# A change to a kernel

A Trainium2 kernel in raw Bass. Each change is traced through the code before it is run; then its result is given, and at the end why.

## The inputs

From the reference program:

~~~python
D_MODEL = 1024
BATCH = 1
SEQ = 1024
DEPTH = 1
SSD_EXPAND = 2
SSD_D_INNER = SSD_EXPAND * D_MODEL
SSD_HEAD_DIM = 64
SSD_N_HEADS = SSD_D_INNER // SSD_HEAD_DIM
SSD_N_GROUPS = 4
SSD_HEADS_PER_GROUP = SSD_N_HEADS // SSD_N_GROUPS
SSD_D_STATE = 128
SSD_CONV_WIDTH = 4
SSD_CHUNK = 128
SSD_CONV_DIM = SSD_D_INNER + 2 * SSD_N_GROUPS * SSD_D_STATE
ATTN_HEAD_DIM = 64
ATTN_N_HEADS = D_MODEL // ATTN_HEAD_DIM
ATTN_N_KV_HEADS = 4
ATTN_REP = ATTN_N_HEADS // ATTN_N_KV_HEADS
ATTN_WINDOW = 128
ATTN_WIDTH = ATTN_N_HEADS * ATTN_HEAD_DIM
KV_WIDTH = ATTN_N_KV_HEADS * ATTN_HEAD_DIM
ROPE_THETA = 10000.0
FFN_D_FF = 2816
FFN_CONV_WIDTH = 3
NORM_EPS = 1e-6
IN_SIZES = (SSD_D_INNER, SSD_CONV_DIM, SSD_N_HEADS, ATTN_WIDTH, KV_WIDTH, KV_WIDTH, D_MODEL, D_MODEL)
IN_PROJ_DIM = sum(IN_SIZES)
kernel_name = "hybrid_ssd_swa_sink_gated_convffn"
~~~

The reference program's inputs, by name, type and shape:

~~~text
x: float32 [1, 1024, 1024]
positions: int32 [1, 1024]
norm_mix_pre_w: float32 [1, 1024]
w_in: float32 [1, 1024, 8736]
ssd_conv_w: float32 [1, 4, 3072]
ssd_conv_b: float32 [1, 3072]
ssd_dt_bias: float32 [1, 32]
ssd_a_log: float32 [1, 32]
ssd_d: float32 [1, 32]
ssd_norm_w: float32 [1, 2048]
ssd_w_out: float32 [1, 2048, 1024]
attn_sinks: float32 [1, 16]
attn_w_out: float32 [1, 1024, 1024]
w_mix_out: float32 [1, 1024, 1024]
norm_mix_post_w: float32 [1, 1024]
norm_ffn_pre_w: float32 [1, 1024]
ffn_w_up: float32 [1, 1024, 5632]
ffn_conv_w: float32 [1, 3, 5632]
ffn_conv_b: float32 [1, 5632]
ffn_w_down: float32 [1, 2816, 1024]
norm_ffn_post_w: float32 [1, 1024]
~~~

## The kernel

This version passes the check below. Parts that the changes do not touch are left out, as marked.

~~~python
from contextlib import ExitStack
import concourse.bass as bass
from concourse import mybir
P = 128
SEQ = 1024
D = 1024
KT = D // P
NT = SEQ // P
HALF = 512
INNER = 2048
NH = 32
NG = 4
HPG = NH // NG
HD = 64
GW = HPG * HD
# ... lines 16 to 25 left out
FF = 2816
FT = FF // P
EPS = 1e-6
# ... lines 29 to 40 left out
AX = mybir.AxisListType.X
# ... lines 42 to 52 left out
def hybrid_block_kernel(nc, A, out):
# ... lines 54 to 64 left out
    with ExitStack() as whole:
        def hold(ctx, name, shape, dt=F32):
            return ctx.enter_context(nc.sbuf_tensor(name, shape, dt))
        ident = hold(whole, "ident", [P, P])
# ... lines 69 to 88 left out
class Stage:
# ... lines 90 to 98 left out
    def sb(self, name, shape, dt=F32):
        return self.ctx.enter_context(self.nc.sbuf_tensor(f"{self.tag}_{name}", shape, dt))
    def ps(self, name, shape):
        return self.ctx.enter_context(self.nc.psum_tensor(f"{self.tag}_{name}", shape, F32))
    def sem(self, name):
        self.used.append(self.nc.alloc_semaphore(name=f"{self.tag}_{name}"))
        return self.used[-1]
# ... lines 106 to 110 left out
    def __init__(self, eng, sem, base=0):
        self.eng, self.sem, self.n, self.base = eng, sem, 0, base
# ... lines 113 to 116 left out
    def wait(self, n=None):
        self.eng.wait_ge(self.sem, self.base + (self.n if n is None else n))
def matmul3(pe, dst, s_hi, s_lo, m_hi, m_lo, first, last):
    pe.matmul(dst, s_hi, m_hi, start=first, stop=False)
    pe.matmul(dst, s_hi, m_lo, start=False, stop=False)
    return pe.matmul(dst, s_lo, m_hi, start=False, stop=last)
# ... lines 123 to 131 left out
class Carry:
    def __init__(self, nc, ctx):
        def hold(name, shape, dt=F32):
            return ctx.enter_context(nc.sbuf_tensor(name, shape, dt))
# ... lines 136 to 143 left out
        self.ps = ctx.enter_context(nc.psum_tensor("ps_zg", [P, 2, HALF], F32))
# ... lines 145 to 147 left out
        at = 0
        def part(of, n, pattern, **sizes):
# ... lines 150 to 157 left out
        at = 0
# ... lines 159 to 170 left out
        def sem(name):
            self.used.append(nc.alloc_semaphore(name=f"carry_{name}"))
            return self.used[-1]
# ... lines 174 to 186 left out
def front(nc, A, rows_s, acs_s, feat_s, tok_s, ident, utri, band, ones, consts_done, u_hi, u_lo,
# ... lines 188 to 192 left out
    with Stage(nc, "fr") as s:
# ... lines 194 to 201 left out
        w_raw, w_hi, w_lo = carry.g_raw, carry.g_hi, carry.g_lo
        ps_a = s.ps("ps_a", [P, SEQ])
        ps = (ps_a[:], carry.ps[:].rearrange("p a n -> p (a n)"))
# ... lines 205 to 240 left out
        hi_done, lo_done, product_done, tap_done, conv_own, conv_done, silu_done, turned, t_out = (
# ... lines 242 to 353 left out
                def do(ins):
                    own.did(ins)
                    own.wait()
# ... lines 357 to 398 left out
        def _(act):
# ... lines 400 to 405 left out
            def root(t):
                act.wait_ge(v_ready, t + 1)
                own.did(act.activation(stat[:, t, 2:3], stat[:, t, 1:2], ACT.Ln))
                own.wait()
                act.activation(stat[:, t, 3:4], stat[:, t, 2:3], ACT.Exp, scale=-0.5).then_inc(r0_ready, 1)
            def split_rows(h):
# ... lines 412 to 415 left out
                act.activation(row_w(c, 0)[:, k:k + 4], carry.row_raw(h), ACT.Copy).then_inc(rw_hi_done, 1)
            def split_u(t):
                act.wait_ge(t_done, t + 1)
                act.activation(u_hi[:, :, t * P:(t + 1) * P], ps_t[:], ACT.Copy).then_inc(u_hi_done, 1)
            def split(i, j):
                f = 2 * i + j
                act.wait_ge(w_in[j], 16 * (i + 1))
                act.activation(w_hi[:, j], w_raw[:, j], ACT.Copy).then_inc(hi_done, 1)
# ... lines 424 to 437 left out
            def table_u():
                act.wait_ge(ins_in, 64)
                act.activation(a_neg[:], alog[:], ACT.Exp).then_inc(a_ready, 1)
                act.wait_ge(u_need, 1)
                act.activation(t3[:], t2[:], ACT.Exp).then_inc(u_ready, 1)
            def table_exps():
# ... lines 444 to 446 left out
                act.activation(cdecay[:], tot[:], ACT.Exp).then_inc(exps_done, 1)
            def table_sin():
                act.wait_ge(ang_ready, 1)
                act.activation(sin_t[:], ang[:], ACT.Sin)
                act.activation(cos_t[:], m_t[:], ACT.Sin, scale=-1.0, bias=half_pi[:]).then_inc(exps_done, 1)
# ... lines 452 to 490 left out
            act.activation(carry.g_hi[:, 0], carry.g_raw[:, 0], ACT.Copy).then_inc(carry.g_hi_done, 1)
# ... lines 492 to 494 left out
            for k in range(KT):
                q = k // 2
                act.wait_ge(carry.z_in[q % 2], 16 * (q // 2 + 1))
                act.activation(carry.z_hi[:, k], carry.z_raw(q)[:, k % 2], ACT.Copy).then_inc(carry.z_hi_done, 1)
            act.wait_ge(carry.seg_min, 1)
            act.activation(carry.a_row[:, 0], carry.a_row[:, 0], ACT.Exp).then_inc(carry.decays_done, 1)
        @block.vector
        def _(dve):
            own = Chain(dve, dve_own)
            def variance(t):
                dve.wait_ge(sq_done, t + 1)
                dve.tensor_scalar(stat[:, t, 1:2], stat[:, t, 0:1], 1.0 / D, EPS, ALU.mult, ALU.add).then_inc(v_ready, 1)
# ... lines 507 to 530 left out
            def split(i, j):
                f = 2 * i + j
                dve.wait_ge(hi_done, f + 1)
                dve.tensor_tensor(w_lo[:, j], w_raw[:, j], w_hi[:, j].bitcast(F32), ALU.subtract).then_inc(lo_done, 1)
# ... lines 535 to 545 left out
            def by_tokens(i, j, first):
# ... lines 547 to 550 left out
                dve.tensor_copy(xt[:, j], ps_t[:]).then_inc(t_out, 1)
            table = Chain(dve, table_own)
            def do(ins):
                table.did(ins)
                table.wait()
            def table_dt():
# ... lines 557 to 560 left out
                dve.scalar_tensor_tensor(t2[:], mx[:], -2.0, t1[:], ALU.mult, ALU.add).then_inc(u_need, 1)
# ... lines 562 to 662 left out
        def _(pe):
# ... lines 664 to 688 left out
            def turn(f, j, first):
# ... lines 690 to 692 left out
                else:
                    pe.wait_ge(t_out, f)
# ... lines 695 to 754 left out
def mixers(nc, A, rows_s, acs_s, feat_s, tok_s, gate_s, o_s, y_s, ident, utri, band, u_hi, u_lo,
           dt_v, acs, ea, decay, cdecay, cos_t, sin_t, carry):
    R2 = HD // 2
    with Stage(nc, "mx") as s:
# ... lines 759 to 768 left out
        kept = carry.raw[:, 0, 0:GW]
# ... lines 770 to 792 left out
        ps_d = s.ps("ps_d", [P, HALF])
        ps_e = s.ps("ps_e", [P, HALF])
        ps_f = s.ps("ps_f", [P, HALF])
# ... lines 796 to 819 left out
        def _(sp):
# ... lines 821 to 834 left out
            def load_z(g, q):
                place = carry.z_late[:, 2 * q - 4:2 * q - 2] if q >= 2 else carry.z_raw(q)
                sp.dma_start(place, A["w_z"][g, :, 2 * q:2 * q + 2]).then_inc(z_in[q % 2], 16)
# ... lines 838 to 880 left out
        def _(pool):
            def group(g, first, last):
                own = Chain(pool, pool_own, g * OWN)
                heads = slice(g * HPG, (g + 1) * HPG)
                def do(ins):
                    own.did(ins)
                    own.wait()
                def rotate(c):
# ... lines 889 to 898 left out
                    pool.tensor_tensor(qr[:, :, R2:HD], m1[:], m2[:], ALU.add).then_inc(rotated, 1)
# ... lines 900 to 904 left out
                for c in range(NT):
# ... lines 906 to 933 left out
                    pool.tensor_tensor(seg[:], (carry.a_row[:, 0] if opening else seg[:]),
                                       cbm[:].unsqueeze(1).to_broadcast([P, HPG, P]), ALU.mult).then_inc(mix_ready, 1)
# ... lines 936 to 952 left out
        def _(act):
            def split_o(k):
# ... lines 955 to 957 left out
                act.activation(carry.o_part(0, k), carry.o_raw[:, k], ACT.Copy).then_inc(o_hi_done, 1)
            def gate_tile(g, c, first):
# ... lines 960 to 963 left out
                act.activation(g_out[:, j], ps_g[:], ACT.Copy).then_inc(gate_out, 1)
                act.wait_ge(gate_out, n + 1)
                act.dma_start(gate_s[4 * g + c // 2, :, j * HALF:(j + 1) * HALF], g_out[:, j]).then_inc(g_stored[j], 16)
            def outputs(g, c, opening, then=()):
# ... lines 968 to 971 left out
                act.activation(y_t[:, j], ps_e[:].rearrange("p (a n) -> p a n", a=4), ACT.Copy).then_inc(y_out, 1)
# ... lines 973 to 975 left out
                act.activation(o_t[:, j], ps_f[:, 0:2 * P].rearrange("p (a n) -> p a n", a=2), ACT.Copy).then_inc(o_out, 1)
# ... lines 977 to 984 left out
            def split_z(g, k):
# ... lines 986 to 988 left out
                act.activation(z_hi[:, k], raw, ACT.Copy).then_inc(z_hi_done, 1)
            def split_gate(w, use):
                act.wait_ge(g_in[w], 16 * (use + 1))
                act.activation(g_hi[:, w], g_raw[:, w], ACT.Copy).then_inc(g_hi_done, 1)
            def group(g, first, last):
                for c in range(NT):
# ... lines 995 to 999 left out
                    act.activation(silu[:], ps_z[:], ACT.Exp, scale=-1.0).then_inc(z_exp_done, 1)
# ... lines 1001 to 1004 left out
                    act.activation(k_t[:, j], ps_a[:, 2 * P:3 * P], ACT.Copy).then_inc(q_ready, 1)
                    if not opening:
                        act.wait_ge(seg_min, n + 1)
                        act.activation(seg[:], seg[:], ACT.Exp).then_inc(decays_done, 1)
# ... lines 1009 to 1011 left out
                    act.activation(silu[:], silu[:], ACT.Ln, bias=one[:]).then_inc(z_ln_done, 1)
                    act.wait_ge(z_ln_done, n + 1)
                    act.activation(silu[:], silu[:], ACT.Exp, scale=-1.0).then_inc(z_sig_done, 1)
# ... lines 1015 to 1017 left out
                    if last and c == NT - 2:
                        act.wait_ge(g_in[1], 16 * (KT + 1))
                        act.activation(carry.out_hi[:], g_raw[:, 1], ACT.Copy).then_inc(out_w_hi_done, 1)
# ... lines 1021 to 1036 left out
                    act.activation(sink_e[:], mx[:, 1], ACT.Exp).then_inc(sink_done, 1)
# ... lines 1038 to 1053 left out
                    act.activation(p_t[:, :, 0:b], ps_s[:].rearrange("p a b (k n) -> p (a b) k n", n=P)[:, :, 0:b],
                                   ACT.Copy).then_inc(p_ready, 1)
# ... lines 1056 to 1058 left out
                    act.activation(stat[:, 2:3], stat[:, 1:2], ACT.Ln).then_inc(act_own, 1)
                    act.wait_ge(act_own, n + 1)
                    act.activation(stat[:, 3:4], stat[:, 2:3], ACT.Exp, scale=-0.5).then_inc(r0_ready, 1)
# ... lines 1062 to 1071 left out
        def _(dve):
# ... lines 1073 to 1082 left out
            def group(g, first, last):
                own = Chain(dve, dve_own, g * OWN)
                heads = bass.ds(g * HPG, HPG)
                def do(ins):
                    own.did(ins)
                    own.wait()
                for c in range(NT):
# ... lines 1090 to 1099 left out
                    dve.tensor_tensor(cbm[:], ps_d[:, 0:P], utri[:], ALU.mult).then_inc(cbm_ready, 1)
# ... lines 1101 to 1137 left out
                    if c == 0:
                        dve.wait_ge(state_done, (NT - 1) * g + 1)
                        dve.tensor_copy(state[:], ps_f[:]).then_inc(state_ready, 1)
                    elif c < NT - 1:
                        do(dve.tensor_tensor(heads_of(kept[:]), heads_of(state[:]), bcast(cdecay[:, c, heads], HD), ALU.mult))
                        dve.wait_ge(state_done, (NT - 1) * g + c + 1)
                        dve.tensor_tensor(state[:], kept[:], ps_f[:], ALU.add).then_inc(state_ready, 1)
# ... lines 1145 to 1156 left out
                    dve.tensor_tensor(xd[:], ps_d[:], xd[:], ALU.add).then_inc(y2_ready, 1)
# ... lines 1158 to 1166 left out
                    dve.tensor_scalar(stat[:, 1:2], stat[:, 0:1], 1.0 / GW, EPS, ALU.mult, ALU.add).then_inc(v_ready, 1)
# ... lines 1168 to 1183 left out
        def _(pe):
# ... lines 1185 to 1245 left out
            def group(g, first, last_group):
                for c in range(NT):
# ... lines 1248 to 1261 left out
                    pe.matmul(ps_d[:, 0:P], bc_f[:, j, 0], bc_f[:, j, 1], start=True, stop=True).then_inc(cb_done, 1)
# ... lines 1263 to 1279 left out
                    if c < NT - 1:
# ... lines 1281 to 1283 left out
                        pe.matmul(ps_f[:], b_tok[:, j], xdec[:], start=True, stop=True).then_inc(state_done, 1)
# ... lines 1285 to 1293 left out
                    for r in range(REP):
                        for b in range(keys // P):
                            last = pe.transpose(ps_s[:, r // 2, r % 2, b * P:(b + 1) * P], sc[:, r, b * P:(b + 1) * P], ident[:])
# ... lines 1297 to 1306 left out
def late(nc, A, gate_s, o_s, y_s, x2_s, ff_s, out, ident, carry):
    TAPS = 3
    BLK = ((0, 5), (5, 6), (11, 6), (17, 5))
    NBK = len(BLK)
    PB = 2 * NBK
    PAIRS = KT // 2
    TH = NT // 2
# ... lines 1314 to 1317 left out
    LAST = FT - 1
    with Stage(nc, "lt") as s:
        def at(name, kb, shape, dt=F32):
            return nc.alloc_sbuf_tensor_at(f"lt_{name}", shape, dt, offset=BASE + int(kb * 1024))
# ... lines 1322 to 1328 left out
        m_hi = [at(f"m_hi{k}", place[0], [P, D], F32R) for k, place in enumerate(m_places)]
        m_lo = [at(f"m_lo{k}", place[1], [P, D], F32R) for k, place in enumerate(m_places)]
        y_t = at("y_t", 144, [P, 3, D])
        sig = at("sig", 156, [P, 2, SEQ])
        post = at("post", 156, [P, D])
        pre = at("pre", 160, [P, D])
        merged = at("merged", 164, [P, KT, SEQ])
        x_t = merged[:, 0:2]
        w_raw = at("w_raw", 196, [P, 2, KT, P])
        w_raw2 = at("w_raw2", 148, [P, 2, KT, P])
        stat = at("stat", 204, [P, 2, NT, 6])
        cw = at("cw", 204.5, [P, FT, 2, TAPS + 1])
        ssq = at("ssq", 205.25, [P, 2, TH, KT])
        v, r0, tmp, r = (at(n, 204.375 + i / 32, [P, 2, TH]) for i, n in enumerate(("v", "r0", "tmp", "r")))
# ... lines 1343 to 1363 left out
        xc_a = at("xc_a", 164, [P, SEQ])
        fo = at("fo", 168, [P, SEQ])
        e_hi = at("e_hi", 172, [P, 4, HALF], F32R)
        e_lo = at("e_lo", 180, [P, 4, HALF], F32R)
        e_f = at("e_f", 180, [P, 4, HALF])
# ... lines 1369 to 1374 stand in the diff
        st_b = at("st_b", 188, [P, 4, HALF])
        st_1 = at("st_1", 80, [P, 4, HALF])
        st_u = at("st_u", 144, [P, 2, HALF])
        st_s = at("st_s", 108, [P, 2, HALF])
        st_r = at("st_r", 116, [P, 1, HALF])
        ps = s.ps("ps", [P, 3, D])
        ps_t = s.ps("ps_t", [P, KT, P])
        ps_f = ps_t[:].rearrange("p (j t) n -> p j t n", j=2)
        bank = [ps[:, n // 2, (n % 2) * HALF:(n % 2 + 1) * HALF] for n in range(6)]
        ps_p1, ps_p6, ps_p2, ps_p4, ps_p3, ps_p5 = bank
        ps_p7 = ps_t[:, 0:KT // 2].rearrange("p k n -> p (k n)")
        up_a, up_b = ps[:, 1], ps[:, 2]
        junk = ps[:, 1, 0:HALF]
# ... lines 1388 to 1403 left out
        c11_done, c12_done, c21_done, c22_done = (s.sem(n) for n in "c11_done c12_done c21_done c22_done".split())
        tap_a_done, tap_b_done, conv_a_own, conv_b_own, conv_a_done, conv_b_done, gelu_done, ff_done, ff_stored = (
            s.sem(n) for n in "tap_a_done tap_b_done conv_a_own conv_b_own conv_a_done conv_b_done gelu_done ff_done ff_stored".split())
        first_in, raw_in = s.sems("first_in", 2), s.sems("raw_in", 2)
        f_in, g_in = s.sems("f_in", 6), s.sems("g_in", 7)
# ... lines 1409 to 1414 stand in the diff
            s.sem(n) for n in "fsq_done fv_ready ln_done fr0_ready out_ready down_own".split())
        block = s.block()
        x_tiles = A["x"].rearrange("(t p) d -> t p d", p=P)
        out_tiles = out.rearrange("(t p) d -> t p d", p=P)
# ... lines 1419 to 1436 left out
        def merge_bank(n):
            return carry.ps[:].rearrange("p a n -> p (a n)") if n == 0 else ps[:, n % 2]
        def mix_slot(t):
            return (t + 2) % 3
        LO, HI = slice(0, KH), slice(KH, KT)
# ... lines 1442 to 1449 left out
        def raw(odd):
            tiles = w_raw if odd else w_raw2
# ... lines 1452 to 1460 left out
        def down_part(hi, k):
            if k < 4:
                ap = (e_lo, e_hi)[hi][:, k]
            elif k < 8:
                ap = a11[1 - hi][:, k - 4]
            elif k < 12:
                ap = s2[1 - hi][:, k - 8]
            elif k < 16:
                ap = s3[1 - hi][:, k - 12]
            elif k < 20:
                ap = a12[1 - hi][:, k - 16]
            else:
                ap = s4[1 - hi][:, k - 20]
            return ap.rearrange("p (a n) -> p a n", a=2)
        FIRST = ((0, e_f[:], 0), (4, h_f[:, 1, LO, 0:HALF], 1), (8, s2_f[:], 2), (12, h_f[:, 1, LO, HALF:SEQ], 3),
# ... lines 1476 to 1478 left out
        def group_of(groups, k):
            return max(n for n, g in enumerate(groups) if g[0] <= k)
# ... lines 1481 to 1488 left out
        def crossed(q):
            return q in (0, PAIRS - 1, PAIRS)
        def block_of(q, p):
            return (p // 2, p % 2) if crossed(q) else (p % NBK, p // NBK)
        def ends(q, j):
# ... lines 1494 to 1499 stand in the diff
            return prods[h][:, :, t * P:(t + 1) * P].rearrange("p (a b) c -> p a b c", a=2)
        def residual(h, t):
            return tokens_of(0, t) if h else row_tile(res[:, t])
        def row_tile(ap):
            return ap.rearrange("p (a b c) -> p a b c", a=2, b=4)
        @block.sync
        def _(sp):
            def load_merge(n):
                if n >= 4:
                    sp.wait_ge(w_lo_done, n - 3)
                sp.dma_start(w_raw[:, n % 2], merge_w(n)).then_inc(w_in[n % 2], 16)
# ... lines 1511 to 1535 left out
            def load_down(m):
                q, p = m // PB, m % PB
                b, j = block_of(q, p)
                k0, n = BLK[b]
# ... lines 1540 to 1544 left out
                sp.dma_start(w_raw[:, m % 2, 0:n], A["w_down"][2 * (q % PAIRS) + j, :, k0:k0 + n]).then_inc(dw_in[m % 2], 16)
# ... lines 1546 to 1554 left out
            for j in range(2):
                sp.wait_ge(w_lo_done, MERGE - 3 + j)
                sp.dma_start(w_raw[:, j], A["w_up"][j]).then_inc(first_in[j], 16)
# ... lines 1558 to 1582 left out
            sp.wait_ge(ff_done, FT)
            sp.dma_start(f_post[:], A["ffn_post_row"].partition_broadcast(P)).then_inc(post_in, 16)
            for m in range(8, 2 * PAIRS * PB):
                load_down(m)
            for t in range(TH):
                sp.wait_ge(out_ready, TH + t + 1)
                sp.dma_start(row_tile(out_tiles[TH + t]), tokens_of(1, t)).then_inc(late_stored, 16)
            sp.wait_ge(late_stored, 16 * TH)
        @block.gpsimd
        def _(pool):
            def sums(t):
                c = slice((t - TH) * P, (t - TH + 1) * P)
                pool.wait_ge(s3_ready, t - TH + 1)
                pool.wait_ge(s1_ready, t - TH + 1)
                pool.tensor_tensor(h0[:, LO, c], s1_f[:, :, c], h0[:, LO, c], ALU.subtract).then_inc(s2_ready, 1)
                pool.wait_ge(s2_ready, t - TH + 1)
# ... lines 1599 to 1633 left out
            for g in (0, 1, 2, 3, 5, 4):
                k, place, n = FIRST[g]
# ... lines 1636 to 1640 left out
                pool.dma_start(place, ff_s[k:k + place.shape[1], :, 0:HALF].rearrange("k p n -> p k n")).then_inc(f_in[g], 16)
            pool.wait_ge(product_done, N_PRODUCTS * LAST)
            pool.wait_ge(ff_done, FT)
            for g, (k, place) in enumerate(SECOND):
                pool.wait_ge(block_used, PB + 2 * g)
                pool.dma_start(place, ff_s[k:k + place.shape[1], :, HALF:SEQ].rearrange("k p n -> p k n")).then_inc(g_in[g], 16)
            for t in range(TH):
                pool.dma_start(res[:, t], x2_s[t]).then_inc(x2_in, 16)
            for t in range(TH):
                pool.wait_ge(out_ready, t + 1)
                pool.dma_start(row_tile(out_tiles[t]), tokens_of(0, t)).then_inc(out_stored, 16)
            pool.wait_ge(out_stored, 16 * TH)
            for t in range(TH):
                pool.dma_start(residual(1, t), row_tile(x2_s[TH + t])).then_inc(late_in, 16)
        @block.scalar
        def _(act):
            def rstd(t, n, src_ap, junk_ap):
                act.activation(junk_ap, src_ap, ACT.Square, accum_out=stat[:, n, t, 0:1]).then_inc(sq_done, 1)
                act.wait_ge(v_ready, 2 * t + n + 1)
                act.activation(stat[:, n, t, 2:3], stat[:, n, t, 1:2], ACT.Ln).then_inc(act_own, 1)
                act.wait_ge(act_own, 2 * t + n + 1)
                act.activation(stat[:, n, t, 3:4], stat[:, n, t, 2:3], ACT.Exp, scale=-0.5).then_inc(r0_ready, 1)
            def split_h(t):
                c = slice(t * P, (t + 1) * P)
                act.wait_ge(turned, t + 1)
                if t < TH:
                    act.activation(h0[:, :, c], ps_t[:], ACT.Copy).then_inc(h0_done, 1)
                    act.activation(h_hi[:, :, c], ps_t[:], ACT.Copy).then_inc(h_hi_done, 1)
                else:
                    act.activation(s1_f[:, :, (t - TH) * P:(t - TH + 1) * P], ps_t[:, HI], ACT.Copy).then_inc(a22_kept, 1)
                    act.activation(h_hi[:, HI, c], ps_t[:, HI], ACT.Copy).then_inc(h_hi_done, 1)
                    act.wait_ge(s3_ready, t - TH + 1)
                    act.activation(h_hi[:, LO, c], h_f[:, 1, LO, c], ACT.Copy).then_inc(s3_hi_done, 1)
            def split_op(n, i, odd, first):
# ... lines 1675 to 1681 left out
                act.activation(hi, src, ACT.Copy).then_inc(op_hi_done, 1)
            def keep_p1(i):
                act.wait_ge(c11_done, i)
                act.wait_ge(product_done, N_PRODUCTS * i - (N_PRODUCTS - 1))
                act.activation(p1[:], ps_p1, ACT.Copy).then_inc(p1_kept, 1)
            def tap_a(i, first):
# ... lines 1688 to 1690 left out
                act.activation(xc_a[:], up_a, ACT.Identity, scale=cw[:, bass.ds(i, 1), 1, TAPS - 1],
                               bias=cw[:, bass.ds(i, 1), 1, TAPS]).then_inc(tap_a_done, 1)
            def tap_b(i, first):
# ... lines 1694 to 1697 left out
                act.activation(xc_b[:], up_b, ACT.Identity, scale=cw[:, bass.ds(i, 1), 0, TAPS - 1],
# ... lines 1699 to 1710 left out
                tap_a(i, False)
                split_op(6, i + 1, next_odd, False)
            def split_down(m):
                n = BLK[block_of(m // PB, m % PB)[0]][1]
# ... lines 1715 to 1721 stand in the diff
                else:
                    act.wait_ge((g_in if h else f_in)[group_of(SECOND if h else FIRST, k)], 16)
# ... lines 1724 to 1733 stand in the diff
            def copy_out(q, j):
                f = 2 * q + j
                act.wait_ge(block_used, PB * q + ends(q, j))
                if f >= 2:
                    act.wait_ge(f_turned, f - 1)
# ... lines 1739 to 1749 stand in the diff
            def split_src(n):
                m = n - EARLY - RAW
                if m >= 0:
                    act.wait_ge(s_in[m % 3], 16 * (m // 3 + 1))
                act.activation(operand(n)[0], src_raw(n), ACT.Copy).then_inc(s_hi_done, 1)
# ... lines 1755 to 1757 left out
            def split_mix(k):
                act.wait_ge(m_in[k % 3], 16 * (k // 3 + 1))
                act.activation(m_hi[k][:], y_t[:, k % 3], ACT.Copy).then_inc(m_hi_done, 1)
            def split_merged(k):
                act.wait_ge(out_done, 2 * KT + k + 1)
                act.wait_ge(o_free, k + 1)
                act.activation(h_hi[:, k], merged[:, k], ACT.Copy).then_inc(c_hi_done, 1)
# ... lines 1765 to 1791 left out
            act.activation(a_hi[:], w_raw[:, 1], ACT.Copy).then_inc(first_hi_done, 1)
            act.wait_ge(first_in[0], 16)
            act.wait_ge(c_lo_done, KT)
            act.activation(b_hi[:], w_raw[:, 0], ACT.Copy).then_inc(first_hi_done, 1)
            for t in range(NT):
# ... lines 1797 to 1799 left out
                rstd(t, 0, ps[:, mix_slot(t)], y_t[:, t % 3])
# ... lines 1801 to 1805 left out
            act.activation(p1[:], ps_p2, ACT.Copy).then_inc(first_kept, 1)
            act.wait_ge(first_done, 3)
            act.activation(u2[:], ps_p3, ACT.Copy).then_inc(first_kept, 1)
            split_h(NT - 1)
            act.wait_ge(s2_ready, TH)
            act.activation(s2_hi[:], h0[:, LO], ACT.Copy).then_inc(sum_hi_done, 1)
# ... lines 1812 to 1814 left out
            act.activation(s1_hi[:], s1_f[:], ACT.Copy).then_inc(sum_hi_done, 1)
            for n in range(2, 4):
                split_op(n, 1, True, True)
            act.wait_ge(s4_ready, TH)
            act.activation(s4_hi[:], h0[:, HI], ACT.Copy).then_inc(sum_hi_done, 1)
# ... lines 1820 to 1855 left out
            for q in range(2 * PAIRS):
                for p in range(PB):
                    m = PB * q + p
                    if 6 <= m + 2 < 2 * PAIRS * PB:
                        split_down(m + 2)
                    if q == PAIRS - 1 and p % 2:
                        act.wait_ge(block_used, m + 1)
                        for k in range(BLK[p // 2][0], sum(BLK[p // 2])):
                            split_ff(1, k)
                    if q and p == 1:
                        squares(2 * q - 2) if crossed(q - 1) else None
                    if q and p == 3:
                        squares(2 * q - 1)
                        if q == PAIRS:
                            root(0)
                    if p == NBK + 2 and not crossed(q):
# ... lines 1872 to 1880 stand in the diff
            def do(ins):
                down.did(ins)
                down.wait()
            def rstd(t, n):
                dve.wait_ge(sq_done, 2 * t + n + 1)
                dve.tensor_scalar(stat[:, n, t, 1:2], stat[:, n, t, 0:1], 1.0 / D, EPS, ALU.mult, ALU.add).then_inc(v_ready, 1)
                dve.wait_ge(r0_ready, 2 * t + n + 1)
                newton(dve, own, stat[:, n, t, 3:4], stat[:, n, t, 1:2], stat[:, n, t, 4:5], stat[:, n, t, 5:6])
            def split_h(t):
                c = slice(t * P, (t + 1) * P)
                if t < TH:
# ... lines 1892 to 1894 left out
                n, e = t - TH + 1, slice((t - TH) * P, (t - TH + 1) * P)
                dve.wait_ge(turned, t + 1)
                if n == 1:
                    dve.wait_ge(h0_done, TH)
                dve.tensor_tensor(h_f[:, 1, LO, c], ps_t[:, LO], h0[:, LO, e], ALU.subtract).then_inc(s3_ready, 1)
                dve.wait_ge(a22_kept, n)
                dve.tensor_tensor(s1_f[:, :, e], ps_t[:, LO], s1_f[:, :, e], ALU.add).then_inc(s1_ready, 1)
# ... lines 1902 to 1912 left out
            def combine(i, product, dst, in_bank, other, sem):
                dve.wait_ge(product_done, N_PRODUCTS * i - (N_PRODUCTS - product))
                dve.tensor_tensor(dst, in_bank, other[:], ALU.add).then_inc(sem, 1)
# ... lines 1916 to 1933 left out
            def conv(i, j, xc, up, tap_done, conv_own, conv_done):
                dve.wait_ge(tap_done, i + 1)
                dve.scalar_tensor_tensor(xc[:, 1:SEQ], up[:, 0:SEQ - 1], cw[:, bass.ds(i, 1), j, 1],
                                         xc[:, 1:SEQ], ALU.mult, ALU.add).then_inc(conv_own, 1)
                dve.wait_ge(conv_own, i + 1)
                dve.scalar_tensor_tensor(xc[:, 2:SEQ], up[:, 0:SEQ - 2], cw[:, bass.ds(i, 1), j, 0],
                                         xc[:, 2:SEQ], ALU.mult, ALU.add).then_inc(conv_done, 1)
# ... lines 1941 to 1963 left out
                for n in range(4, 6):
                    split_op(n, i + 1, next_odd)
                conv_a(i)
                split_op(6, i + 1, next_odd)
# ... lines 1968 to 1996 stand in the diff
            def split_merge(n):
                dve.wait_ge(w_hi_done, n - 1)
                dve.tensor_tensor(w_lo[:, n % 2], w_raw[:, n % 2], w_hi[:, n % 2].bitcast(F32), ALU.subtract).then_inc(w_lo_done, 1)
            def split_src(n):
                hi, lo = operand(n)
# ... lines 2002 to 2009 left out
            def gate(n):
# ... lines 2011 to 2018 left out
                else:
                    dve.tensor_tensor(sig[:, j], sig[:, j], ps[:, j], ALU.mult).then_inc(scaled, 1)
                    dve.wait_ge(scaled, n - KT + 1)
                    dve.wait_ge(out_done, n - KT + 1)
                    dve.tensor_tensor(merged[:, f], merged[:, f], sig[:, j], ALU.add).then_inc(out_done, 1)
# ... lines 2024 to 2044 left out
            dve.tensor_tensor(a_lo[:], w_raw[:, 1], a_hi[:].bitcast(F32), ALU.subtract).then_inc(first_lo_done, 1)
            dve.wait_ge(first_hi_done, 2)
            dve.tensor_tensor(b_lo[:], w_raw[:, 0], b_hi[:].bitcast(F32), ALU.subtract).then_inc(first_lo_done, 1)
            dve.wait_ge(rows_in, 32)
            for t in range(NT):
                j, y = t % 2, y_t[:, t % 3]
                rstd(t, 0)
                dve.scalar_tensor_tensor(y, ps[:, mix_slot(t)], stat[:, 0, t, 5:6], post[:], ALU.mult, ALU.mult).then_inc(y_ready, 1)
                dve.wait_ge(y_ready, t + 1)
                dve.wait_ge(x_in[j], 16 * (t // 2 + 1))
                dve.tensor_tensor(x_t[:, j], x_t[:, j], y, ALU.add).then_inc(x2_ready, 1)
# ... lines 2056 to 2061 left out
            dve.tensor_tensor(ps_p2, ps_p4, p1[:], ALU.add).then_inc(c11_done, 1)
# ... lines 2063 to 2065 left out
            dve.tensor_tensor(ps_p3, ps_p5, u2[:], ALU.add).then_inc(c12_done, 1)
# ... lines 2067 to 2069 left out
            dve.tensor_tensor(ps_p4, ps_p1, p1[:], ALU.add).then_inc(c21_done, 1)
            for n in range(2):
                split_op(n, 1, True)
            dve.wait_ge(s2_ready, TH)
# ... lines 2074 to 2076 left out
            dve.tensor_tensor(ps_p5, ps_p6, u2[:], ALU.add).then_inc(c22_done, 1)
# ... lines 2078 to 2120 left out
            for q in range(2 * PAIRS):
                for p in range(PB):
                    m = PB * q + p
                    if 6 <= m + 2 < 2 * PAIRS * PB:
                        split_down(m + 2)
                    if q == PAIRS - 1 and p % 2:
                        for k in range(BLK[p // 2][0], sum(BLK[p // 2])):
                            split_ff(1, k)
                    if q and p == 1 and crossed(q - 1):
                        to_tokens(2 * q - 2)
                    if q and p == 3:
                        to_tokens(2 * q - 1)
                        if q == PAIRS:
                            down_rstd(0)
                            dve.wait_ge(x2_in, 16 * TH)
                    if p == NBK + 2 and not crossed(q):
# ... lines 2137 to 2148 stand in the diff
                pe.wait_ge(h_ready, t + 1)
                if t:
                    pe.wait_ge(h_lo_done, t)
                    pe.wait_ge(h0_done, min(t, TH))
                for k in range(KT):
                    last = pe.transpose(ps_t[:, k], y_t[:, t % 3, k * P:(k + 1) * P], ident[:])
                last.then_inc(turned, 1)
            def mix(t, k):
                for h in range(2):
                    last = matmul3(pe, ps[:, mix_slot(t), h * HALF:(h + 1) * HALF], h_hi[:, k, t * P:(t + 1) * P],
# ... lines 2159 to 2167 left out
            def pair(i, second):
# ... lines 2169 to 2184 left out
                if second:
                    pe.wait_ge(s1_ready, TH)
# ... lines 2187 to 2196 left out
                    pe.wait_ge(sum_lo_done, 3)
                product(ps_p3, b22, s4, True, True).then_inc(product_done, 1)
                op(5)
                pe.wait_ge(conv_a_done, i)
# ... lines 2201 to 2206 stand in the diff
                    pe.wait_ge(t_out, f - 1)
                    pe.wait_ge(fsq_done, f - 1)
                for t in range(TH):
                    last = pe.transpose(ps_f[:, f % 2, t], d_f[:, f % 2, t * P:(t + 1) * P], ident[:])
                last.then_inc(f_turned, 1)
# ... lines 2212 to 2265 left out
            pe.wait_ge(h_lo_done, TH)
# ... lines 2267 to 2277 left out
            pe.wait_ge(s3_lo_done, TH)
# ... lines 2279 to 2282 left out
            with pe.Fori(2, FT) as i:
                pair(i, False)
            for q in range(2 * PAIRS):
# ... lines 2286 to 2288 left out
                if q == 1:
                    pe.wait_ge(conv_b_done, FT)
                if q >= 2:
                    pe.wait_ge(f_out, 2 * q - 2)
                for p in range(PB):
                    m = PB * q + p
                    b, j = block_of(q, p)
                    pe.wait_ge(dw_lo_done, m + 1)
                    for k in range(BLK[b][0], sum(BLK[b])):
# ... lines 2298 to 2313 stand in the diff
    import numpy as np
    def tiles(w, width):
        k, n = w.shape
        return np.ascontiguousarray(w.reshape(k // P, P, n // width, width).transpose(2, 1, 0, 3))
    def columns(*rows):
# ... lines 2319 to 2322 left out
    w_up = ffn_w_up[0].reshape(D, 2, FT, P).transpose(0, 2, 1, 3).reshape(D, 2 * FF)
    conv = [r.reshape(2, FT, P) for r in (*ffn_conv_w[0], ffn_conv_b[0])]
    head_order = [(h % 2) * 2 + h // 2 for h in range(REP)]
    freq = (10000.0 ** (-np.arange(HD // 2, dtype=np.float32) * 2.0 / HD)).astype(np.float32)
    return {
# ... lines 2328 to 2343 left out
        "w_mix": np.ascontiguousarray(w_mix_out[0].reshape(KT, P, D).transpose(1, 0, 2)),
# ... lines 2345 to 2351 left out
def kernel(**inputs):
# ... lines 2353 to 2360 left out
    out = nc.dram_tensor("out", (SEQ, D), F32, kind="ExternalOutput").ap()
    hybrid_block_kernel(nc, aps, out)
    got = run_bass_kernel_spmd(nc, [arrays], core_ids=[0])
    return got.results[0]["out"].reshape(1, SEQ, D)
~~~

## The check

Each version is built for the chip and then run in the instruction-level simulator with its race detector on. The run must end, and the outputs must be finite and agree with the reference within bounds. A version can fail by a data race, a semaphore race, a deadlock, NaN or inf, wrong values, a read of memory that it has not written, or a refusal by the build. The simulator fills memory that was never written with NaN and refuses most reads of bytes that still belong to an earlier tile. The race detector takes semaphore waits and drains, with what follows from them, as order. Queue order serves between TensorE's matmuls and transposes, except in the row-tile case below; on another engine it does not order a compute instruction's write after an earlier compute instruction's read, whatever the distance. It also counts as data races, when nothing orders them, two engines on one PSUM bank and 32-partition quadrant, reads included; two matmuls from different row tiles of one tiling mode into one bank and quadrant; and two Pool instructions in which different Q7 cores both read or both write the same 16 partitions, the cores being counted from each operand's start partition. A wait on an engine's compute instruction covers its earlier compute instructions. Most reads of SBUF or PSUM bytes last written under another tensor's name are refused, padding included.

## Change 1, to the kernel above

~~~diff
--- before.py
+++ after.py
@@ -1369,6 +1369,7 @@
         d_hi = at("d_hi", 148, [P, 2, KT, P], F32R)
         d_lo = at("d_lo", 136, [P, 2, KT, P], F32R)
         d_f = at("d_f", 156, [P, 2, HALF])
+        d_kept = [(at(f"k{n}_hi", kb, [P, KT, P], F32R), at(f"k{n}_lo", kb + 4, [P, KT, P], F32R)) for n, kb in enumerate((80, 188))]
         f_post = at("f_post", 160, [P, D])
         res = at("res", 120, [P, TH, D])
         prods = at("prod0", 64, [P, KT, HALF]), at("prod1", 120, [P, KT, HALF])
@@ -1409,6 +1410,7 @@
         dw_in, dw_hi_done, dw_lo_done = s.sems("dw_in", 2), s.sem("dw_hi_done"), s.sem("dw_lo_done")
         post_in, x2_in, late_in, out_stored, late_stored = (
             s.sem(n) for n in "post_in x2_in late_in out_stored late_stored".split())
+        last_done = s.sem("last_done")
         block_used, f_hi_done, f_lo_done, f_out, f_turned, t_out = (
             s.sem(n) for n in "block_used f_hi_done f_lo_done f_out f_turned t_out".split())
         fsq_done, fv_ready, ln_done, fr0_ready, out_ready, down_own = (
@@ -1494,6 +1496,11 @@
             return PB if j else (PB - 1 if crossed(q) else NBK)
         def ps_d(q, j):
             return ps[:, 2 if q % 2 else 0, j * HALF:(j + 1) * HALF]
+        def down_w(m):
+            kept = m - (2 * PAIRS * PB - NBK)
+            if 0 <= kept < 2:
+                return d_kept[kept][0][:], d_kept[kept][1][:]
+            return d_hi[:, m % 2], d_lo[:, m % 2]
         def by_features(h, f):
             return prods[h][:, f]
         def tokens_of(h, t):
@@ -1715,7 +1722,7 @@
                 if m >= 2:
                     act.wait_ge(block_used, m - 1)
                 act.wait_ge(dw_in[m % 2], 16 * (m // 2 + 1))
-                act.activation(d_hi[:, m % 2, 0:n], w_raw[:, m % 2, 0:n], ACT.Copy).then_inc(dw_hi_done, 1)
+                act.activation(down_w(m)[0][:, 0:n], w_raw[:, m % 2, 0:n], ACT.Copy).then_inc(dw_hi_done, 1)
             def split_ff(h, k):
                 if k == LAST:
                     act.wait_ge(ff_done, FT)
@@ -1724,10 +1731,10 @@
                 if k == LAST and not h:
                     act.wait_ge(product_done, N_PRODUCTS * (LAST - 1) + 5)
                 act.activation(down_part(True, k), ff_of(h, k), ACT.Copy).then_inc(f_hi_done, 1)
-            def squares(f):
+            def squares(f, ts=range(TH), part=0):
                 h, j = f // KT, f % 2
-                act.wait_ge(t_out, f + 1)
-                for t in range(TH):
+                act.wait_ge(t_out, f + part + 1)
+                for t in ts:
                     ins = act.activation(junk[:, t * P:(t + 1) * P], ps_f[:, j, t], ACT.Square,
                                          accum_out=ssq[:, h, t, f % KT:f % KT + 1])
                 ins.then_inc(fsq_done, 1)
@@ -1739,11 +1746,19 @@
                 else:
                     act.wait_ge(ff_done, FT)
                 act.activation(d_f[:, j], ps_d(q, j), ACT.Copy).then_inc(f_out, 1)
-            def root(h):
-                act.wait_ge(fv_ready, h + 1)
-                act.activation(tmp[:, h], v[:, h], ACT.Ln).then_inc(ln_done, 1)
-                act.wait_ge(ln_done, h + 1)
-                act.activation(r0[:, h], tmp[:, h], ACT.Exp, scale=-0.5).then_inc(fr0_ready, 1)
+            def root(h, ts=slice(0, TH), part=0):
+                act.wait_ge(fv_ready, h + part + 1)
+                act.activation(tmp[:, h, ts], v[:, h, ts], ACT.Ln).then_inc(ln_done, 1)
+                act.wait_ge(ln_done, h + part + 1)
+                act.activation(r0[:, h, ts], tmp[:, h, ts], ACT.Exp, scale=-0.5).then_inc(fr0_ready, 1)
+            def last_tile(part):
+                f, c = 2 * KT - 1, slice(part * HALF // 2, (part + 1) * HALF // 2)
+                act.wait_ge(last_done, part + 1)
+                if not part:
+                    act.wait_ge(f_turned, f - 1)
+                act.activation(d_f[:, 1, c], ps_d(2 * PAIRS - 1, 1)[:, c], ACT.Copy).then_inc(f_out, 1)
+                squares(f, range(2 * part, 2 * part + 2), part)
+                root(1, slice(2 * part, 2 * part + 2), part)
             def split_merge(n):
                 act.wait_ge(w_in[n % 2], 16 * (n // 2))
                 act.activation(w_hi[:, n % 2], w_raw[:, n % 2], ACT.Copy).then_inc(w_hi_done, 1)
@@ -1872,9 +1887,10 @@
                         squares(2 * q)
                     if p + 1 == ends(q, 0):
                         copy_out(q, 0)
-                copy_out(q, 1)
-            squares(2 * KT - 1)
-            root(1)
+                if q < 2 * PAIRS - 1:
+                    copy_out(q, 1)
+            for part in range(2):
+                last_tile(part)
         @block.vector
         def _(dve):
             own, down = Chain(dve, dve_own), Chain(dve, down_own)
@@ -1968,29 +1984,30 @@
             def split_down(m):
                 n = BLK[block_of(m // PB, m % PB)[0]][1]
                 dve.wait_ge(dw_hi_done, m + 1)
-                dve.tensor_tensor(d_lo[:, m % 2, 0:n], w_raw[:, m % 2, 0:n], d_hi[:, m % 2, 0:n].bitcast(F32),
+                dve.tensor_tensor(down_w(m)[1][:, 0:n], w_raw[:, m % 2, 0:n], down_w(m)[0][:, 0:n].bitcast(F32),
                                   ALU.subtract).then_inc(dw_lo_done, 1)
             def split_ff(h, k):
                 dve.wait_ge(f_hi_done, h * FT + k + 1)
                 dve.tensor_tensor(down_part(False, k), ff_of(h, k), down_part(True, k).bitcast(F32),
                                   ALU.subtract).then_inc(f_lo_done, 1)
-            def to_tokens(f):
+            def to_tokens(f, ts=slice(0, TH), part=0):
                 h, j = f // KT, f % 2
-                dve.wait_ge(f_turned, f + 1)
+                dve.wait_ge(f_turned, f + part + 1)
                 if h:
                     dve.wait_ge(out_ready, TH)
-                place = by_features(h, f % KT).rearrange("p (t c) -> p t c", c=P)
-                dve.tensor_tensor(place, ps_f[:, j], f_post[:, (f % KT) * P:(f % KT + 1) * P].unsqueeze(1).to_broadcast([P, TH, P]),
+                place = by_features(h, f % KT).rearrange("p (t c) -> p t c", c=P)[:, ts]
+                dve.tensor_tensor(place, ps_f[:, j, ts],
+                                  f_post[:, (f % KT) * P:(f % KT + 1) * P].unsqueeze(1).to_broadcast([P, ts.stop - ts.start, P]),
                                   ALU.mult).then_inc(t_out, 1)
-            def down_rstd(h):
-                dve.wait_ge(fsq_done, KT * (h + 1))
-                do(dve.tensor_reduce(v[:, h], ssq[:, h], AX, ALU.add))
-                dve.tensor_scalar(v[:, h], v[:, h], 1.0 / D, EPS, ALU.mult, ALU.add).then_inc(fv_ready, 1)
-                dve.wait_ge(fr0_ready, h + 1)
-                do(dve.tensor_tensor(tmp[:, h], r0[:, h], r0[:, h], ALU.mult))
-                do(dve.tensor_tensor(tmp[:, h], tmp[:, h], v[:, h], ALU.mult))
-                do(dve.tensor_scalar(tmp[:, h], tmp[:, h], -0.5, 1.5, ALU.mult, ALU.add))
-                do(dve.tensor_tensor(r[:, h], r0[:, h], tmp[:, h], ALU.mult))
+            def down_rstd(h, ts=slice(0, TH), part=0):
+                dve.wait_ge(fsq_done, KT * (h + 1) + part)
+                do(dve.tensor_reduce(v[:, h, ts], ssq[:, h, ts], AX, ALU.add))
+                dve.tensor_scalar(v[:, h, ts], v[:, h, ts], 1.0 / D, EPS, ALU.mult, ALU.add).then_inc(fv_ready, 1)
+                dve.wait_ge(fr0_ready, h + part + 1)
+                do(dve.tensor_tensor(tmp[:, h, ts], r0[:, h, ts], r0[:, h, ts], ALU.mult))
+                do(dve.tensor_tensor(tmp[:, h, ts], tmp[:, h, ts], v[:, h, ts], ALU.mult))
+                do(dve.tensor_scalar(tmp[:, h, ts], tmp[:, h, ts], -0.5, 1.5, ALU.mult, ALU.add))
+                do(dve.tensor_tensor(r[:, h, ts], r0[:, h, ts], tmp[:, h, ts], ALU.mult))
             def output(h, t):
                 dve.scalar_tensor_tensor(tokens_of(h, t), tokens_of(h, t), r[:, h, t:t + 1], residual(h, t), ALU.mult,
                                          ALU.add).then_inc(out_ready, 1)
@@ -2137,12 +2154,14 @@
                         to_tokens(2 * q)
                     if q == PAIRS and p >= NBK:
                         output(0, p - NBK)
-            to_tokens(2 * KT - 1)
-            down_rstd(1)
             dve.wait_ge(late_in, 16 * TH)
-            for t in range(TH):
-                dve.wait_ge(t_out, 2 * KT)
-                output(1, t)
+            for part in range(2):
+                ts = slice(2 * part, 2 * part + 2)
+                to_tokens(2 * KT - 1, ts, part)
+                down_rstd(1, ts, part)
+                for t in range(2 * part, 2 * part + 2):
+                    dve.wait_ge(t_out, 2 * KT + part)
+                    output(1, t)
         @block.tensor
         def _(pe):
             def turn(t):
@@ -2201,6 +2220,16 @@
                 product(ps_p2, b21, a12, True, True).then_inc(product_done, 1)
                 op(6)
                 product(ps_p4, t4, a22, True, True).then_inc(product_done, 1)
+            def last_product(m, n, k, part):
+                w_h, w_l = down_w(m)
+                return matmul3(pe, ps_d(2 * PAIRS - 1, 1)[:, part * HALF // 2:(part + 1) * HALF // 2], w_h[:, n], w_l[:, n],
+                               down_part(True, k)[:, part], down_part(False, k)[:, part], k == 0, k == FT - 1)
+            def turn_last(part):
+                f = 2 * KT - 1
+                pe.wait_ge(f_out, f + part + 1)
+                for t in range(2 * part, 2 * part + 2):
+                    last = pe.transpose(ps_f[:, 1, t], d_f[:, 1, t * P:(t + 1) * P], ident[:])
+                last.then_inc(f_turned, 1)
             def turn_down(f):
                 pe.wait_ge(f_out, f + 1)
                 if f >= 2:
@@ -2298,16 +2327,29 @@
                         if q % PAIRS == 0 and j == 0:
                             pe.wait_ge(f_lo_done, FT * (q // PAIRS) + k + 1)
                         n = k - BLK[b][0]
-                        last = matmul3(pe, ps_d(q, j).rearrange("p (a n) -> p a n", a=2), d_hi[:, m % 2, n], d_lo[:, m % 2, n],
-                                       down_part(True, k), down_part(False, k), k == 0, k == FT - 1)
-                    last.then_inc(block_used, 1)
+                        w_h, w_l = down_w(m)
+                        if 2 * q + j == 2 * KT - 1:
+                            last = last_product(m, n, k, 0)
+                        else:
+                            last = matmul3(pe, ps_d(q, j).rearrange("p (a n) -> p a n", a=2), w_h[:, n], w_l[:, n],
+                                           down_part(True, k), down_part(False, k), k == 0, k == FT - 1)
+                    last.then_inc(last_done if m == 2 * PAIRS * PB - 1 else block_used, 1)
                     if q and p == 0 and crossed(q - 1):
                         turn_down(2 * q - 2)
                     if q and p == 2:
                         turn_down(2 * q - 1)
                     if p == NBK + 1 and not crossed(q):
                         turn_down(2 * q)
-            turn_down(2 * KT - 1)
+            for b in range(NBK):
+                m = 2 * PAIRS * PB - NBK + b
+                for n in range(BLK[b][1]):
+                    last = last_product(m, n, BLK[b][0] + n, 1)
+                if b == 1:
+                    pe.wait_ge(t_out, 2 * KT - 2)
+                    pe.wait_ge(fsq_done, 2 * KT - 2)
+                    turn_last(0)
+            last.then_inc(last_done, 1)
+            turn_last(1)
 def lay_out(x, positions, norm_mix_pre_w, w_in, ssd_conv_w, ssd_conv_b, ssd_dt_bias, ssd_a_log, ssd_d,
             ssd_norm_w, ssd_w_out, attn_sinks, attn_w_out, w_mix_out, norm_mix_post_w,
             norm_ffn_pre_w, ffn_w_up, ffn_conv_w, ffn_conv_b, ffn_w_down, norm_ffn_post_w):
~~~

### Trace

1. The diff, hunk by hunk.
 - Adds `d_kept`: k0_hi at 80 KiB, k0_lo at 84, k1_hi at 188, k1_lo at 192, each `[P, KT, P]` F32R.
 - Adds semaphore `last_done`.
 - Adds `down_w(m)`, which picks a weight place by m.
 - Scalar `split_down` writes through `down_w`.
 - `squares`, `root` gain `ts` and `part`; a new `last_tile(part)` copies half of `ps_d(7, 1)` into `d_f[:, 1]`.
 - The Scalar tail: `copy_out(7, 1)`, `squares(15)` and `root(1)` become two `last_tile` calls.
 - Vector `split_down`, `to_tokens`, `down_rstd` are parameterised; the Vector tail runs in two parts.
 - Tensor gains `last_product`, `turn_last`; the last weight tile is computed as columns 0:256, then 256:512, with `last_done` on each end.

2. Constants: KT = 8, PAIRS = 4, PB = 8, NBK = 4, FT = 22, TH = 4, so m runs 0..63. q = 7 is not `crossed`, so `block_of(7, p)` gives b = p % 4, j = p // 4; j = 1 covers m = 60..63, with 5, 6, 6, 5 k-tiles. `kept = m - 60`, so m = 60, 61 use `d_kept`, m = 62 uses `d_hi[:, 0]`, m = 63 uses `d_hi[:, 1]`. All four weight blocks stay live for the second pass, as no later m exists.

3. Do the kept bytes collide? Each tile is 8·128·4 = 4096 bytes. k0 covers 80..88, the same range as `st_1`; k1 covers 188..196, the range of `st_b`, and ends where `w_raw` begins. `prod0` covers 64..80, `prod1` and `res` 120..136, `d_lo` 136..144, `d_hi` 148..156, `e_lo` 180..188: none overlaps. The staging data is split during q = 3, and PE waits `f_lo_done` up to 2·FT in q = 4; the Scalar write for m = 60 waits `block_used` 59, which follows that. The places of a11, s2, s3, a12 and s4 are left out, so their distance from 80..88 is not shown. Reads of k0 and k1 cover n = 0..4 and 0..5, the same n that Scalar and Vector write.

4. Does the missing `block_used` increment of m = 63 strand a wait? The count ends at 63. `split_down(63)` waits 62, `copy_out(7, 0)` waits 56 + 4 = 60. The only 64 was in `copy_out(7, 1)`, now skipped by `if q < 2 * PAIRS - 1`. Nothing printed waits for it.

5. Semaphore walk of the tail.
 - `f_out` is 15 after tile 14; `last_tile(0)` makes it 16, `last_tile(1)` 17. `turn_last(0)` waits 16, `turn_last(1)` waits 17.
 - `f_turned`: 15 after tile 14, then 16, 17. `to_tokens(15, ts, part)` waits 16, 17. The `f_turned` 14 wait in part 0 frees `d_f[:, 1]`, last turned as tile 13.
 - `t_out`: 16, 17; `squares` waits 16, 17. `fsq_done`: 16, 17; `down_rstd` waits 16 and 17.
 - `fv_ready`, `ln_done`, `fr0_ready`: 2 then 3, matched by `h + part + 1`.
 The moved `late_in` wait depends on `out_ready` 4 from q = 4, not on the tail. No cycle appears.

6. `ps_f[:, 1]` is one 2 KiB bank. Can `turn_last(1)` write t = 2, 3 while part 0 is read there? It waits `f_out` 17, which comes after Scalar's `squares` part 0 in that engine's order, and that call waited `t_out` 16, Vector's read. Closed. `turn_last(0)` waits `t_out` 14 and `fsq_done` 14, so tile 13's readers are finished.

7. Accumulation flags: part 0 starts with `k == 0` and finishes at k = 21 before part 1 starts. The part 1 start clears the written-bits of the whole bank but, per the Trainium skill's PSUM page, not the data. Part 0's finished sums survive, and part 1 restarts its own columns, so the numbers hold.

8. Which bank holds the two parts? `ps` is `[P, 3, D]`, 4096 bytes per middle index, two banks each. `ps_d(7, 1)` is `ps[:, 2, 512:1024]`: exactly 2048 bytes, one bank, index 5. Part 0 is its columns 0:256, part 1 its columns 256:512. Both lie in the same bank, and both span all 128 partitions.

9. Is Scalar's read of part 0 ordered against PE's writes of part 1? Scalar: `act.wait_ge(last_done, part + 1)` passes at 1, set by the last matmul of m = 63, k = 21, part 0. It then waits `f_turned` 14, already met by p = 2 of q = 7, and runs `act.activation(d_f[:, 1, c], ps_d(2 * PAIRS - 1, 1)[:, c], ACT.Copy)`, reading bank 5.
 PE after that increment has p = 7: none of the `turn_down` branches fires. The loop `for b in range(NBK)` begins at once with `last_product(60, 0, 0, 1)`, writing bank 5 columns 256:512. For b = 0 and b = 1 that is 11 k-tiles, 33 matmuls, before any wait. The first wait on Scalar's copy is `pe.wait_ge(f_out, f + part + 1)` inside `turn_last(0)`, after those matmuls.
 Nothing makes the copy precede these matmuls, nor the reverse: Scalar's wait covers only part 0's end.

10. Could disjoint columns excuse it? The PSUM page of the Trainium skill says that TensorE writes and a ScalarE read in one bank and quadrant collide even at different addresses, and that ordering must be by bank and quadrant. The check counts the same pair as a race. The columns do not help.

11. Remaining places: Vector's part 0 reads `ps_f` bank index 1, in a tensor separate from `ps`. `junk` is `ps[:, 1, 0:512]`, bank 2, and PE writes only bank 5 and the `ps_f` bank in the tail. `last_product` slices `[:, part]` of the `p a n` view give 256 columns, matching the output width.

12. Weighing: semaphore counts, space and written-bits hold on the printed lines. The pair in step 9 is unordered whatever the timing, and in practice overlaps directly, since PE continues immediately while Scalar starts its copy. The forecast is a data race on PSUM bank 5 between the ScalarE copy of part 0 and the TensorE matmuls of part 1.

Verdict before the run: it fails with a data race (chance of passing: 4 in 100).

### Result

The version failed with a data race.

~~~text
PsumBankConflict: PSUM bank conflict (core 0): Activation READ(lt_ps) and the earlier PE WRITE(lt_ps) both use PSUM bank 5, partitions 0-31, and nothing orders them: the earlier instruction is PE instruction #9336 and engine Activation is only synchronized with PE instructions through #9316.
Prior Instruction I-16513 :  PE Matmult out=[dt.float32@lt_ps_set+2816:[[3072, 128], [1, 256]]] in=[dt.float32r@lt_h_lo_10437_set+2304:[[8192, 128], [1, 256]], dt.float32r@lt_k1_hi_10504_set+128:[[1024, 128], [1, 128]]] start_tensor_calc=False stop_tensor_calc=False tile_size=(128, 128) tile_position=(0, 0) 
Current Instruction I-12057 : ACT Activation wait:S[lt_f_turned]>=14 out=[dt.float32@lt_d_f_10501_set+512:[[1024, 128], [1, 256]]] in=[dt.float32@lt_ps_set+2560:[[3072, 128], [1, 256]], 0, 1, 0] func=ActivationFunctionType.Copy  update:S[lt_f_out]++1
~~~

## Trying a fix

Step 9 found this: Activation reads part 0 in bank 5 (+2560), synchronized through PE #9316, part 0's last matmul; #9336, twenty later in part 1, writes +2816 there. Part 1 needs another bank: `ps_d(6, 1)`, bank 1, copied out before `turn_down(13)` passes `f_out` 14.

~~~diff
--- before.py
+++ after.py
@@ -1757,5 +1757,5 @@
                 if not part:
                     act.wait_ge(f_turned, f - 1)
-                act.activation(d_f[:, 1, c], ps_d(2 * PAIRS - 1, 1)[:, c], ACT.Copy).then_inc(f_out, 1)
+                act.activation(d_f[:, 1, c], ps_d(2 * PAIRS - 1 - part, 1)[:, c], ACT.Copy).then_inc(f_out, 1)
                 squares(f, range(2 * part, 2 * part + 2), part)
                 root(1, slice(2 * part, 2 * part + 2), part)
@@ -2223,5 +2223,5 @@
             def last_product(m, n, k, part):
                 w_h, w_l = down_w(m)
-                return matmul3(pe, ps_d(2 * PAIRS - 1, 1)[:, part * HALF // 2:(part + 1) * HALF // 2], w_h[:, n], w_l[:, n],
+                return matmul3(pe, ps_d(2 * PAIRS - 1 - part, 1)[:, part * HALF // 2:(part + 1) * HALF // 2], w_h[:, n], w_l[:, n],
                                down_part(True, k)[:, part], down_part(False, k)[:, part], k == 0, k == FT - 1)
             def turn_last(part):
~~~

Part 0 stays in bank 5 and part 1 uses bank 1, so Scalar's copy and the later matmuls share no bank. PE passed `f_out` 14 at p = 2 of q = 7, after bank 1's last copy; `junk` is bank 2. Part 1 starts with its own flag at k = 0, and no count or allocation changes. The remaining risk is that the kept tiles at 80..88 meet a tile in the left-out lines, with wrong values hidden behind the race. A pass is likely. Chance of passing: 88 in 100.

The patched version passed the check.

The run confirms that giving part 1 a bank of its own closes the race; the patched version was not run on a chip. This cures the fault without any added wait, so part 0's copy may still overlap part 1's matmuls, and nothing of the change is given up. The pass also clears the forecast's worry about the kept tiles at 80..88, within what the check sees.

## Why change 1 failed

The deciding rule is from the Trainium skill's PSUM page: two engines must be kept apart by bank and quadrant, disjoint columns included. Before the change Scalar copied this tile once, after `block_used` reached 64, and no later matmul wrote that bank. On a chip an overlap would raise `PSUM_COLLISION` and can corrupt the read (not run).

The trace in hindsight. The forecast was right. Step 9 decided it with step 8's bank arithmetic, and the message names a pair of that kind, inside step 9's 33 matmuls. Step 12's "in practice overlaps directly" is a guess about timing; the detector reports only missing order. Step 3 leaves the places of a11, s2, s3, a12 and s4 open because they are left out; the patched version keeps `d_kept` and passed, so the check found no fault there. Step 7's written-bits argument was tested by neither run: the first stopped at the race, and the patched version puts the two parts in different banks.

To carry over. When a PSUM result is split into column halves so that one can be drained early, check whether the matmuls of the other half still write the same bank and quadrants while the drain is unawaited.
